# A change to a kernel

A Trainium2 kernel in Tile. Each change is traced through the code before it is run; then its result is given, and at the end why.

## The inputs

From the reference program:

~~~python
D_MODEL = 1024
BATCH = 1
SEQ = 256
DEPTH = 2
GRID_W = 64
CTX_LEN = 256
D_MIX = D_MODEL
N_HEADS_MLA = 8
QK_NOPE_DIM = 64
QK_ROPE_DIM = 32
QK_HEAD_DIM = QK_NOPE_DIM + QK_ROPE_DIM
V_HEAD_DIM = 64
Q_LORA_RANK = 384
KV_LORA_RANK = 256
D_ATTN = N_HEADS_MLA * V_HEAD_DIM
D_CONV = D_MIX // 4
CONV_WIDTH = 31
D_POOL = D_MIX // 4
POOL_WINDOWS = (2, 4, 8, 16)
POOL_GROUP_DIM = D_POOL // len(POOL_WINDOWS)
ROPE_THETA = 10000.0
Q_BLOCK = 128
OFF_Q = 0
OFF_KV = OFF_Q + Q_LORA_RANK
OFF_KR = OFF_KV + KV_LORA_RANK
OFF_CONV = OFF_KR + QK_ROPE_DIM
OFF_POOL = OFF_CONV + 2 * D_CONV
D_IN = OFF_POOL + D_POOL
N_GROUPS = 4
EXPERTS_PER_GROUP = 8
N_EXPERTS = N_GROUPS * EXPERTS_PER_GROUP
TOP_K_IN_GROUP = 2
D_EXPERT = D_MODEL // 4
LN_EPS = 1e-5
RMS_EPS = 1e-6
DEEPNORM_ALPHA = (2 * DEPTH) ** 0.25
DEEPNORM_BETA = (8 * DEPTH) ** -0.25
kernel_name = "hymba_mla_conformer_pool_hmoe_diffusion_trunk"
~~~

The reference program's inputs, by name, type and shape:

~~~text
x: float32 [1, 256, 1024]
c: float32 [1, 1024]
ctx: float32 [1, 256, 1024]
c_ctx: float32 [1024]
w_ada: float32 [2, 1024, 6144]
b_ada: float32 [2, 6144]
w_in: float32 [2, 1024, 1440]
g_q: float32 [2, 384]
w_uq: float32 [2, 384, 768]
g_kv: float32 [2, 256]
w_ukv: float32 [2, 256, 1024]
conv_w: float32 [2, 31, 256]
conv_b: float32 [2, 256]
conv_ln_g: float32 [2, 256]
conv_ln_b: float32 [2, 256]
pool_w: float32 [2, 4, 64, 64]
pool_scale: float32 [2, 256]
w_out: float32 [2, 1024, 1024]
ln1_g: float32 [2, 1024]
ln1_b: float32 [2, 1024]
w_router_group: float32 [2, 1024, 4]
b_router_group: float32 [2, 4]
w_router_expert: float32 [2, 1024, 32]
b_router_expert: float32 [2, 32]
w_gate: float32 [2, 32, 1024, 256]
w_up: float32 [2, 32, 1024, 256]
w_down: float32 [2, 32, 256, 1024]
ln2_g: float32 [2, 1024]
ln2_b: float32 [2, 1024]
~~~

## The kernel

This version passes the check below. Parts that the changes do not touch are left out, as marked.

~~~python
import math
from contextlib import ExitStack, nullcontext
import concourse.bass as bass
import concourse.tile as tile
from concourse import mybir
from concourse.bass import ds
from concourse._compat import with_exitstack
FT = mybir.dt.float32
FR = mybir.dt.float32r
BF = mybir.dt.bfloat16
I32 = mybir.dt.int32
AF = mybir.ActivationFunctionType
OP = mybir.AluOpType
AX = mybir.AxisListType
D = 1024
L = 2
# ... lines 17 to 21 left out
ALPHA = (2 * L) ** 0.25
# ... lines 23 to 27 left out
PA = (0, 1)
VP = (5, 7, 9)
# ... lines 30 to 42 left out
def trunk(ctx: ExitStack, tc: tile.TileContext, a, out, dbg=None, cap=CAP):
    nc = tc.nc
    V, S, G, T = nc.vector, nc.scalar, nc.gpsimd, nc.tensor
    MP = bass.MemoryType.PSUM
    def dump(name, ap):
        if dbg is not None and name in dbg:
            nc.gpsimd.dma_start(dbg[name], ap)
    per = ctx.enter_context(tc.tile_pool(name="per", bufs=1))
# ... lines 51 to 56 left out
    def in_src(l, which=(0, 1, 2)):
        w = a["w_in"][l].rearrange("(p j) c -> p j c", j=8)
        for k in which:
            n, c0 = "agp"[k], (672, 928, 1184)[k]
# ... lines 61 to 75 left out
    def out_src(l):
        w = a["w_out"][l].rearrange("(b p) c -> p b c", p=128)
        for hf in range(2):
            for bb in (1, 0):
                plan.append((("out", l, hf, bb), w[:, 4 * bb:4 * bb + 4, 512 * hf:512 * hf + 512], (4, 512)))
# ... lines 81 to 86 left out
    def exp_src(l):
        def piece(nm, key, pick):
            plan.append(((nm,) + key, lambda: expert(nm, l, pick), (2, 1024)))
# ... lines 90 to 95 left out
        for i in range(E // 2):
# ... lines 97 to 101 left out
            elif i + 1 == E // 2:
                if AHEAD[l]:
                    pair("wd", i - 1)
                for hf in range(2):
                    n = CUT[l][hf]
                    plan.append((("wd", l, 2 * i + hf), lambda hf=hf, i=i, n=n: [
# ... lines 108 to 110 left out
            if l == L - 1 and i == VP[1]:
                picked("g0")
                picked("g1")
            if l == L - 1 and i == VP[2]:
                picked("wd")
    for l in range(L):
# ... lines 117 to 131 left out
        uq_src(l)
        for key in ((0, 3), (0, 4), (0, 5)) if l == 0 else ((1, 4),):
            ada_src(*key)
        out_src(l)
        for sec in (1, 0) if l == 0 else (5,):
            ada_src(1, sec)
        exp_src(l)
# ... lines 139 to 145 stand in the diff
        pump()
    def pump():
        while issued[0] < len(plan) and free:
            key, src, shp = plan[issued[0]]
            if key == ("ada", 0, 0, 0):
                nc.sync.dma_start(misc[:, 1536:2191], a["ppack"][0])
            if key == ("ada", 0, 2, 0):
# ... lines 153 to 155 left out
            if callable(src):
                src = src()
                for k, w in enumerate(src):
# ... lines 159 to 162 left out
            live[key] = v, t
            issued[0] += 1
    def get(key):
        return live[key][0]
    def done(key):
        t = live.pop(key)[1]
        if not any(t is r for r in retired):
            free.append(t)
# ... lines 171 to 175 left out
    x = per.tile([128, 4, D], FT, name="x")
# ... lines 177 to 182 left out
    for k in range(RING):
        slot(per.tile([128, 2048], FT, name=f"ring{k}"))
# ... lines 185 to 188 left out
    def small(l):
        nc.scalar.dma_start(rw, a["rpack"][l])
# ... lines 191 to 193 left out
        P = {"gq": pk[:, 0:3], "gkv": pk[:, 3:5], "prm": pk[:, 5:75].rearrange("p (b k) -> p b k", b=2),
# ... lines 195 to 198 left out
    G.iota(iot, pattern=[[1, 512]], base=1, channel_multiplier=0, allow_small_or_imprecise_dtypes=True)
    tokid = per.tile([128, 4], FT, name="tokid")
    G.iota(tokid, pattern=[[128, 4]], base=1, channel_multiplier=1, allow_small_or_imprecise_dtypes=True)
    ident = per.tile([128, 128], FT, name="ident")
    V.tensor_scalar(ident, iot[:, :128], tokid[:, 0:1], None, op0=OP.is_equal)
# ... lines 204 to 210 left out
    S.activation(sg, cv, AF.Tanh, scale=0.5)
    V.scalar_tensor_tensor(sg, sg, 1.0, cv, op0=OP.add, op1=OP.mult)
# ... lines 213 to 215 left out
    G.iota(d4, pattern=[[-1, 4]], base=4, channel_multiplier=0, allow_small_or_imprecise_dtypes=True)
    d8 = per.tile([128, 8], FT, name="d8")
    G.iota(d8, pattern=[[-1, 8]], base=8, channel_multiplier=0, allow_small_or_imprecise_dtypes=True)
    caps = per.tile([128, 7], FT, name="caps")
    G.iota(caps, pattern=[[cap, 7]], base=cap, channel_multiplier=0, allow_small_or_imprecise_dtypes=True)
# ... lines 221 to 224 left out
    def big(tag, shape, dt, name):
        return per.tile(shape, dt, tag=tag, name=name, bufs=2 if tag == "w" else 1)
    def blocks(tags, n, m, dt, name):
        out_ = []
        for tag in tags.split():
            k = min(n - len(out_), (2048 if tag[0] == "c" or tag[2] == "a" else 1024) // m)
            if k > 0:
                t = big(tag, [128, k, m], dt, name)
                out_ += [t[:, i, :] for i in range(k)]
        return out_
    B0, B1, C0, C1 = "b0a b0d b0b", "b1a b1d b1b", "c0a c0b", "c1a c1b"
# ... lines 236 to 239 left out
    def ada_mm(l, sec, ps, j0, j1):
        k = PLACE[sec][1]
        for jq in range(j0, j1):
            w = get(("ada", l, sec, jq))
            for jj in range(2):
                j = 2 * jq + jj
                for q in range(4):
                    T.matmul(ps[32 * q:32 * q + 32, :256], scw[:, j, 6 - 2 * k:38 - 2 * k],
                             w[:, jj, q * 256:q * 256 + 256], start=(j == 0), stop=(j == 7),
                             skip_group_check=True, tile_position=(0, 32 * q))
# ... lines 250 to 258 left out
        ps = psum()
        ada_mm(l, sec, ps, 0, 4)
        ada_add(l, sec, ps)
    def ada_scales(l, rows, e):
        A = misc[:, 1024:1280]
# ... lines 264 to 267 left out
    def ada_rows(l, rows):
        A = misc[:, 1024:1280]
# ... lines 270 to 272 left out
        V.tensor_tensor(B, B, raw[l, 1], op=OP.add)
# ... lines 274 to 282 left out
    def row_to_all(dst, src, r, q0, nq, eng=None):
        v = src.rearrange("(q r) c -> r q c", r=32)[r:r + 1, q0:q0 + nq]
        (eng or nc.sync).dma_start(dst.rearrange("p (q c) -> p q c", q=nq), v.to_broadcast([128, nq, 256]))
# ... lines 286 to 291 left out
    def opening(l, P):
        hw = halved(P)
        cA, cB = ada_channels(*ada_rows(l, P["rows"]))
# ... lines 295 to 300 left out
    def mixing(l, P, norm):
        nq = 4 if l == 0 else 2
        NQ = 128 * nq
        ns = nq // 2
        with ExitStack() as cs:
            sb = cs.enter_context(tc.tile_pool(name=f"A{l}", bufs=1, reuse_waits="tile"))
            pp = cs.enter_context(tc.tile_pool(name=f"PA{l}", bufs=8, space=MP, reuse_waits="tile"))
# ... lines 308 to 311 left out
            def t2(dt, n=512):
                return sb.tile([128, n], dt, tag="t2", name="t2", bufs=T2[l])
# ... lines 314 to 349 left out
            if l:
                hw, cA, cB = P["hw"], P["cA"], P["cB"]
            def tokens_T(s_):
                cols = slice(256 * s_, 256 * s_ + 256)
                for jp in range(4):
# ... lines 355 to 369 left out
                    hh, hl = (hTt[n][k][:, j:j + 2, cols] for n in range(2))
                    hv = hf.rearrange("p (j c) -> p j c", j=2)
                    S.activation(hh, hv, AF.Copy)
                    (G if TL[s_][jp] == "G" else V).tensor_tensor(hl, hv, hh.bitcast(FT), op=OP.subtract)
# ... lines 374 to 392 left out
            if l == 0:
# ... lines 394 to 407 left out
                cA = channels(A0)
# ... lines 409 to 425 left out
                def gated(b, bias, half_):
                    th, pb = t2(FT), t2(FT)
                    for s in range(2):
                        cols = slice(256 * s, 256 * s + 256)
# ... lines 430 to 436 left out
                for j in range(8):
                    for s in range(2):
                        cols = slice(256 * s, 256 * s + 256)
# ... lines 440 to 461 left out
                cB = channels(B0_)
# ... lines 463 to 478 left out
                            (V if XTU[j] == "V" else G).tensor_scalar(x_, x_, cA[:, j, s:s + 1], cB[:, j, s:s + 1],
                                                                      op0=OP.mult, op1=OP.add)
# ... lines 481 to 567 left out
            def lowrank(nm, toks, width, pss, n0=0, n1=4):
                for n in range(n0, n1):
                    hh, jq = divmod(n, 2)
# ... lines 571 to 680 left out
            def k_pair(hp):
                ps = psum()
                cols = slice(128 * hp, 128 * hp + 128)
# ... lines 684 to 691 left out
            def q_pair(hp):
                w = get(("uq", l, hp // 2))
                wh, wl = wsplit(w[:, :, 256 * (hp % 2):256 * (hp % 2) + 256], 768)
                for e in range(2):
                    ps = psum()
                    cols = slice(128 * e, 128 * e + 128)
# ... lines 698 to 760 left out
            PS, PN, PT = {}, {}, {}
# ... lines 762 to 782 left out
            def softmax(h):
# ... lines 784 to 786 left out
                for t in range(nq):
                    s_, w_ = (PS[h][t], PN[h][t]) if t < 2 else (
# ... lines 789 to 856 left out
            def bc_row(src, r, dst=None):
                tl = dst or [t2(FT) for _ in range(2)]
                for hf in range(2):
                    row_to_all(tl[hf], src, r, 2 * hf, 2)
# ... lines 861 to 866 left out
            def router(A_, B_):
                cA, cB = ada_channels(A_, B_)
                wb = sb.tile([128, ns, 8, 36], FT, tag="wb", name="wb")
                onesf = t2(FT)[:, :128]
                G.memset(onesf, 1.0)
                for s in range(ns):
# ... lines 873 to 875 left out
                    for k, (w_, c) in enumerate(((wb[:, s], cA), (sh, cB))):
# ... lines 877 to 880 left out
                    sm_ = sb.tile([128, 72], FT, tag=f"sums{s}", name="sums")
                    S.activation(sm_[:, :36], ps[:, :36], AF.Copy)
                    V.tensor_tensor(sm_[:, 36:], ps[:, 36:72], P["brb"], op=OP.add)
                    wrs.append(wb[:, s])
                    sums.append(sm_)
                return cA, cB
# ... lines 887 to 892 left out
            for h in range(H):
# ... lines 894 to 906 left out
                if h == 5:
                    A_, B_ = ada_rows(l, rows)
                    dA = to_dram(A_, "dA")
            with tc.issue_after(kept_sm[H - 1].ins):
                cA, cB = router(A_, B_)
            if l:
                lg_ = [bc_row(a["rpack"][l, :, 2, :], r) for r in (LN2PG, LN2PB)]
                slot(big("k2", [128, 2048], FT, "slot"))
                for c in ("c0", "c1"):
                    slot(big(c + "b", [128, 2048], FT, "slot"))
                for n, (t, hf) in enumerate([(t, hf) for hf in range(2) for t in range(nq)]):
                        e = G if RES[n] == "G" else V
# ... lines 919 to 924 stand in the diff
                for t_ in lg1_:
                    for h_ in t_:
                        S.activation(h_, h_, AF.Copy, scale=ALPHA)
            if ns == 2:
                dB = to_dram(B_, "dB")
                kt2 = big("k2", [128, 4, 512], FT, "kt2")
                ga = [bc_row(dA, SC2 + s, [kt2[:, 2 * s + k, :] for k in range(2)]) for s in range(ns)]
                be = [bc_row(dB, SC2 + s) for s in range(ns)]
            st = sb.tile([128, 4, 2, 6], FT, tag="st", name="st")
            lg = per.tile([128, 4, 36], FT, tag="lg", name="lg")
            mvs, hTs = [], {}
            todo = [(1, s_, j) for s_ in ((1, 0) if l == 0 else (5,)) for j in range(4)]
            held = {}
            def fill_ada(n):
                for _ in range(min(n, len(todo))):
                    l_, s_, j = todo.pop(0)
                    if j == 0:
                        held[s_] = psum()
                    ada_mm(l_, s_, held[s_], j, j + 1)
            def rows_T(t):
                hTs[t] = big(("b1d", "b1b")[t % 2], [128, D], FT, "hT")
                for c in range(2):
                    ps = psum()
                    for k in range(4):
                        T.transpose(ps[:, k * 128:(k + 1) * 128], x[:, t, 4 * c + k::8], ident)
# ... lines 950 to 952 left out
                    else:
                        S.activation(o, ps, AF.Copy)
            def logits(t):
                s_, (rstd, nmr) = t // 2, mvs[t]
                ps = psum()
                for j in range(8):
                    T.matmul(ps[:, :36], hTs[t][:, 128 * j:128 * j + 128], wrs[s_][:, j, :36], start=(j == 0), stop=(j == 7))
                if l == 0:
                    V.tensor_tensor(lg[:, t, :], ps[:, :36], sums[s_][:, 36:], op=OP.add)
                    return
                off = sb.tile([128, 36], FT, tag="off", name="off", bufs=2)
                V.scalar_tensor_tensor(off, sums[s_][:, :36], nmr, sums[s_][:, 36:], op0=OP.mult, op1=OP.add)
                V.scalar_tensor_tensor(lg[:, t, :], ps[:, :36], rstd, off, op0=OP.mult, op1=OP.add)
            def merge(t, hf):
                cols = slice(hf * 512, (hf + 1) * 512)
                o = ops[hf][t] if hf else t2(FT)
                V.tensor_tensor(o, ops[hf][t], gate[t // 2][hf], op=OP.mult)
                V.scalar_tensor_tensor(x[:, t, cols], x[:, t, cols], ALPHA, o, op0=OP.mult, op1=OP.add)
            def stats(t):
                V.bn_stats(st[:, t, 1, :], x[:, t, 512:])
                mv = sb.tile([128, 4], FT, tag="mv", name="mv", bufs=4)
                stats_chain(st[:, t], mv[:, 0:2], mv[:, 2:3], mv[:, 3:4])
                mvs.append((mv[:, 2:3], mv[:, 3:4]))
                S.activation(x[:, t, :], x[:, t, :], AF.Identity, bias=mv[:, 3:4], scale=mv[:, 2:3])
# ... lines 977 to 985 left out
            for t in range(nq):
# ... lines 987 to 990 left out
            if l:
                for k in range(2):
                    slot(big("w", [128, 2048], FT, "slot"))
            if l:
                behind(nq)
            else:
                for t in range(nq):
                    merge(t, 1)
                    stats(t)
                rows_T(0)
                for t in range(nq):
                    fill_ada(FILL[l][t])
                    if t + 1 < nq:
                        rows_T(t + 1)
# ... lines 1005 to 1030 stand in the diff
            V.tensor_tensor(ahead, iot[:, None, 0:8].to_broadcast([128, 8, 8]), iot[:, 0:8, None].to_broadcast([128, 8, 8]),
                            op=OP.is_lt)
            def rt(shape, nm):
                n = math.prod(shape)
                v = scr[:, so[0]:so[0] + n]
                so[0] += n
                if len(shape) == 2:
# ... lines 1038 to 1041 left out
            def keep_(shape, nm, dt=FT):
                return per.tile([128] + shape, dt, tag=f"r_{nm}", name=nm)
# ... lines 1044 to 1051 left out
            V.tensor_tensor(gs, gl, r1.to_broadcast([128, nb, 4]), op=OP.subtract)
# ... lines 1053 to 1077 left out
            for t in range(nb):
                T.matmul(ps[:, t * 32:(t + 1) * 32], upper, Mv[:, t, :], start=True, stop=(t == 0),
                         skip_group_check=True)
                for t_ in range(t):
                    T.matmul(ps[:, t * 32:(t + 1) * 32], ones, Mv[:, t_, :], start=False, stop=(t_ == t - 1),
                             skip_group_check=True)
            for t in range(nb):
                T.matmul(ps[:, 128:160], ones, Mv[:, t, :], start=(t == 0), stop=(t == nb - 1),
                         skip_group_check=True)
            pos = keep_([nb, 32], "pos")
            V.scalar_tensor_tensor(pos, ps[:, :nb * 32].rearrange("p (b e) -> p b e", b=nb), 1.0, Mv,
                                   op0=OP.add, op1=OP.mult)
            g_ = big("b1d", [128, nb, 4, 64], FR, "g")
            hot0 = V.tensor_tensor(g_, iot[:, None, None, :64].to_broadcast([128, nb, 4, 64]),
                                   pos[:, :, 0:4, None].to_broadcast([128, nb, 4, 64]), op=OP.is_equal)
            g_ = g_.rearrange("p b s k -> p b (s k)")
            cnt = keep_([32], "cnt")
            V.tensor_copy(cnt, ps[:, 128:160])
# ... lines 1096 to 1104 left out
            V.tensor_tensor(dm, m[1], m[0], op=OP.subtract)
# ... lines 1106 to 1116 left out
            C = keep_([nb, 4, 8], "C")
            G.tensor_tensor(C, g1b, c8[:, :, None, :].to_broadcast([128, nb, 4, 8]), op=OP.mult)
            info = keep_([nb, 16, 6], "info", FR)
            Cp = C.rearrange("p b g (i s) -> p b (g i) s", s=2)
            G.tensor_copy(info[:, :, :, 0], tokid[:, :nb, None].to_broadcast([128, nb, 16]))
            G.tensor_scalar(info[:, :, :, 5], tokid[:, :nb, None].to_broadcast([128, nb, 16]), -NONE - 1.0, None, op0=OP.add)
            G.tensor_copy(info[:, :, :, 1:3], Cp)
            last_info = G.tensor_tensor(info[:, :, :, 3:5], Cp, info[:, :, :, 1:3].bitcast(FT), op=OP.subtract)
            dump(f"C{l}", C.rearrange("p b g e -> p b (g e)"))
            dump(f"pos{l}", pos)
            fill_ada(8)
            with tc.issue_after(hot0.ins):
                for s_ in held:
                    ada_add(1, s_, held[s_])
            if l:
                dA = to_dram(ada_scales(l, rows, V), "dA")
                retired.extend(early)
                slot(cr[:, 0:2048])
                slot(misc[:, 0:2048])
            if l:
                with tc.issue_after(last_info.ins):
                    for t in range(nq):
                        for hf in range(2):
# ... lines 1140 to 1147 stand in the diff
        with ExitStack() as cs:
            sb = cs.enter_context(tc.tile_pool(name=f"M{l}", bufs=1, reuse_waits="tile"))
            pp = cs.enter_context(tc.tile_pool(name=f"PM{l}", bufs=1, space=MP, reuse_waits="tile"))
            def pbank(tag):
                return pp.tile([128, 512], FT, tag=tag, name=tag, bufs=2)
            def gu_bank():
                return pp.tile([128, 512], FT, tag="gu", name="gu", bufs=2)
            def rt(shape, nm, dt=FT):
                return sb.tile([128] + shape, dt, tag=f"r_{nm}", name=nm)
            if last:
                XTS = [big(b, [128, 4, 256], FT, "xt") for b in ("b0b", "b1b")]
            else:
                xt_ = big("w", [128, 8, 256], FT, "xt")
                XTS = [xt_[:, 0:4, :], xt_[:, 4:8, :]]
            GT, IW, XT, O, kept = {}, {}, {}, {}, {}
            if last:
                lnb = sb.tile([128, 2, 512], FT, tag="lnb", name="lnb")
            wv = sb.tile([128, 1, 1024], FT, tag="wv", name="wv") if last else big("b0a", [128, 1, 1024], FT, "wv")
            def onehot(posv, n, tag="g"):
                g = sb.tile([128, nb, n, 64], FR, tag=tag, name=tag, bufs=1)
                V.tensor_tensor(g, iot[:, None, None, :64].to_broadcast([128, nb, n, 64]),
                                posv[:, :, :, None].to_broadcast([128, nb, n, 64]), op=OP.is_equal)
                return g.rearrange("p b s k -> p b (s k)")
            def slots(key, g, c0, infov, gt=None):
                pi = pbank("y")
                for t in range(nb):
                    T.matmul(pi[:, :6], g[:, t, c0:c0 + 128], infov[:, t, :], start=(t == 0), stop=(t == nb - 1))
                own = key == "o"
                iw = sb.tile([128, 8], FT, tag="iwo" if own else "iw", name="iw", bufs=1 if own else 6)
                S.activation(iw[:, :6], pi[:, :6], AF.Copy)
                IW[key] = iw
                if own:
                    placed(key, gt)
            def placed(key, gt=None):
                own, iw = key == "o", IW[key]
                V.tensor_tensor(iw[0:64, 6:7], iw[0:64, 1:2], iw[0:64, 3:4], op=OP.add)
                V.tensor_tensor(iw[64:128, 6:7], iw[64:128, 2:3], iw[64:128, 4:5], op=OP.add)
                if gt is None:
                    gt = sb.tile([128, nb * 128], FR, tag="gto" if own else "gt", name="gt", bufs=1 if own else 4)
                V.tensor_scalar(gt, iot[:, :nb * 128], iw[:, 0:1], None, op0=OP.is_equal)
                GT[key] = gt
            def fetch_v():
                ix = sb.tile([128, 1], I32, tag="ix", name="ix", bufs=2)
                V.tensor_scalar(ix, IW["o"][:, 5:6], NONE, None, op0=OP.add)
                G.indirect_dma_start(out=kept["xo"], out_offset=None, in_=h2d[:, :],
                                     in_offset=bass.IndirectOffsetOnAxis(ap=ix[0:64, 0:1], axis=0),
                                     bounds_check=128 * nb - 1, oob_is_err=False)
            def fetch(q):
                for k in range(2):
                    ix = sb.tile([128, 1], I32, tag="ix", name="ix", bufs=2)
                    V.tensor_scalar(ix, IW[2 * q + k][:, 5:6], NONE, None, op0=OP.add)
# ... lines 1199 to 1222 stand in the diff
                        j = 2 * part + jj
                        sc_, sh_ = (m[:, j, SC2:SC2 + 1] for m in mod)
                        if jj:
                            S.activation(o_[:, jj], i_[:, jj], AF.Identity, bias=sh_, scale=sc_)
                        else:
                            kept["x"] = V.tensor_scalar(o_[:, jj], i_[:, jj], sc_, sh_, op0=OP.mult, op1=OP.add)
                elif part % 2:
                    S.activation(o_, i_, AF.Copy)
                else:
                    V.tensor_copy(o_, i_)
            def half(gu, xt, o0, ws, h):
                for j in range(4 * h, 4 * h + 4):
                    for s in range(2):
                        T.matmul(gu[64 * s:64 * s + 64, :].rearrange("p (g c) -> p g c", g=2),
                                 xt[h][:, j % 4, o0 + 64 * s:o0 + 64 * s + 64],
                                 ws[s].rearrange("p g (j c) -> p g j c", j=4)[:, :, j % 4, :],
                                 start=(j == 0), stop=(j == 7), skip_group_check=True, tile_position=(0, 64 * s))
            def hidden(gu):
                th = sb.tile([128, 256], FT, tag="th", name="th", bufs=1)
                hd = sb.tile([128, 256], FT, tag="hd", name="hd", bufs=1)
                S.activation(th, gu[:, 0:256], AF.Tanh, scale=0.5)
                V.scalar_tensor_tensor(hd, th, 1.0, gu[:, 0:256], op0=OP.add, op1=OP.mult)
                kept["last"] = V.tensor_tensor(hd, hd, gu[:, 256:512], op=OP.mult)
                return hd
            def turn(hd):
                ps = pbank("y")
                for k in range(2):
                    T.transpose(ps[:, k * 128:k * 128 + 128], hd[:, k::2], ident)
                return ps[:, :256].rearrange("p (k c) -> p k c", k=2)
            def hid_T(hd, tag="ht"):
                ht = sb.tile([128, 512], FT, tag="g", name="ht", bufs=1)[:, :256] if tag == "g" else \
                    sb.tile([128, 256], FT, tag="ht", name="ht", bufs=1)
                ht = ht.rearrange("p (k c) -> p k c", k=2)
                S.activation(ht, turn(hd), AF.Copy)
                return ht
            def by_rows(*ws):
                return lambda s_, k, c, n: ws[s_][:, k, c:c + n]
            def by_cuts(*ws):
                return lambda s_, k, c, n: ws[c // 512][:, 2 * (c % 512 // n) + s_, k * n:k * n + n]
            def weighted(key, ps, oh, ol):
                w = IW[key][:, 6:7]
                S.activation(oh, ps, AF.Copy, scale=w)
                V.scalar_tensor_tensor(ol, ps, w, oh.bitcast(FT), op0=OP.mult, op1=OP.subtract)
            def down(key, ht, ws, oh, ol, cuts=(512, 512), tags=("d", "d")):
                for hf in range(2):
                    n = cuts[hf]
                    for c in range(512 * hf, 512 * hf + 512, n):
                        ps = pbank(tags[hf])
                        for k in range(2):
                            for s in range(2):
                                T.matmul(ps[64 * s:64 * s + 64, :n], ht[:, k, 64 * s:64 * s + 64],
                                         ws(s, k, c, n), start=(k == 0), stop=(k == 1),
                                         skip_group_check=True, tile_position=(0, 64 * s))
                        weighted(key, ps[:, :n], oh[:, c:c + n], ol[:, c:c + n])
            def scatter(t, items, gates, eng=G, halves=(0, 1), cuts=((0, 512),)):
                m = len(items)
                for hf, (c0, n) in [(hf, cut) for hf in halves for cut in cuts]:
                    cols = slice(hf * 512 + c0, hf * 512 + c0 + n)
                    ps = pbank("y")[:, :n]
                    for i, key in enumerate(items):
                        for k in range(2):
                            r, c = (slice(0, 128), cols) if key != "o" else (slice(64 * hf, 64 * hf + 64), slice(0, 512))
                            T.matmul(ps, GT[key][r, t * 128:(t + 1) * 128], O[key][k][r, c],
                                     start=(i == 0 and k == 0), stop=(i == m - 1 and k == 1))
                    tm = sb.tile([128, 512], FT, tag="tm", name="tm", bufs=3)[:, :n]
                    V.tensor_tensor(tm, ps, gates[t // 2][hf][:, c0:c0 + n], op=OP.mult)
                    eng.tensor_tensor(x[:, t, cols], x[:, t, cols], tm, op=OP.add)
            NP = E // 2
# ... lines 1291 to 1298 stand in the diff
                tl = [tl[:, k, :] for k in range(2)]
                for k, t_ in enumerate(tl):
                    row_to_all(t_, dA, G2 + k * (ns - 1), 2 * k * (2 - ns), n, nc.gpsimd if last else None)
                v = [t_[:, 512 * hf:512 * hf + 512] for t_ in tl for hf in range(ns)]
                return [v[2 * s_:2 * s_ + 2] for s_ in range(ns)]
            if last:
                g2 = gate2()
            else:
# ... lines 1307 to 1317 stand in the diff
            novf, novi = rt([1], "novf"), rt([1], "novi", I32)
            V.tensor_tensor(ov, cnt[:, :, None].to_broadcast(ov.shape), caps[:, None, :ov.shape[2]].to_broadcast(ov.shape),
                            op=OP.is_gt)
            V.tensor_reduce(novf, ov.rearrange("p a b -> p (a b)"), op=OP.add, axis=AX.X)
            V.tensor_copy(novi, novf)
            nov = nc.values_load(novi[0:1, 0:1], min_val=0, max_val=(256 * nb) // cap)
            rem, posr = rt([32], "rem"), rt([nb, 32], "posr")
            def left():
                V.tensor_scalar(rem, cnt, -float(cap), None, op0=OP.add)
                V.tensor_scalar(posr, pos, -float(cap), None, op0=OP.add)
            def number(ei):
                return nc.values_load(ei[0:1, 0:1], min_val=0, max_val=E - 1)
            def pick():
                e1, mx1, ei, d32 = rt([32], "e1"), rt([1], "mx1"), rt([1], "ei", I32), rt([32], "d32")
                V.tensor_scalar(d32, iot[:, 0:32], -1.0, 33.0, op0=OP.mult, op1=OP.add)
                V.tensor_reduce(mx1, rem, op=OP.max, axis=AX.X)
                V.tensor_scalar(e1, rem, mx1, None, op0=OP.is_equal)
                V.tensor_tensor(e1, e1, d32, op=OP.mult)
                V.tensor_reduce(mx1, e1, op=OP.max, axis=AX.X)
                V.tensor_scalar(e1, e1, mx1, None, op0=OP.is_equal)
                V.tensor_scalar(mx1, mx1, -1.0, 32.0, op0=OP.mult, op1=OP.add)
                V.tensor_copy(ei, mx1)
                return e1, ei
            def take(e1, own=""):
                eb = e1[:, None, :].to_broadcast([128, nb, 32])
                t32, pv2, w_ = rt([nb, 32], "t32"), rt([nb, 2], "pv2" + own), rt([nb, 1], "wt")
                inf = rt([nb, 6], "inf" + own, FR)
                V.tensor_tensor(t32, posr, eb, op=OP.mult)
                for k in range(2):
                    V.tensor_reduce(pv2[:, :, k], t32, op=OP.add, axis=AX.X)
                V.tensor_tensor(t32, C.rearrange("p b g e -> p b (g e)"), eb, op=OP.mult)
                V.tensor_reduce(w_[:, :, 0], t32, op=OP.add, axis=AX.X)
                for k in (0, 5):
                    V.tensor_scalar(inf[:, :, k], tokid[:, :nb], -NONE - 1.0 if k else 0.0, None, op0=OP.add)
                for k in (1, 2):
                    V.tensor_copy(inf[:, :, k:k + 1], w_)
                for k in (3, 4):
                    V.tensor_tensor(inf[:, :, k:k + 1], w_, inf[:, :, 1:2].bitcast(FT), op=OP.subtract)
                V.scalar_tensor_tensor(rem, e1, -float(cap), rem, op0=OP.mult, op1=OP.add)
# ... lines 1357 to 1365 stand in the diff
                        T.matmul(gu[64 * s:64 * s + 64, 0:256], XT["v"][h][:, j, :], w[:, s - ss[0], 256 * j:256 * j + 256],
                                 start=(h == 0 and j == 0), stop=(h == 1 and j == 3), skip_group_check=True,
                                 tile_position=(0, 64 * s))
            def pass_hidden(gu):
                hd = sb.tile([128, 256], FT, tag="xv", name="hd")
                S.activation(hd[:64], gu[:64, 0:256], AF.Tanh, scale=0.5)
                V.scalar_tensor_tensor(hd[:64], hd[:64], 1.0, gu[:64, 0:256], op0=OP.add, op1=OP.mult)
                S.activation(hd[64:], gu[64:, 0:256], AF.Copy)
                return hd
            def pass_T(hd):
                ps = turn(hd)
                ht = sb.tile([128, 2, 128], FT, tag="go", name="ht", bufs=1)
                S.activation(ht[:, :, 64:], ps[:, :, 64:], AF.Copy)
                V.tensor_tensor(ht[:, :, :64], ps[:, :, :64], ht[:, :, 64:], op=OP.mult)
                return ht
            def pass_down(ps, ht, wd, ks=(0, 1)):
                for k in ks:
                    for s in range(2):
                        T.matmul(ps[64 * s:64 * s + 64, :], ht[:, k, :64], wd[:, k - ks[0], 512 * s:512 * s + 512],
                                 start=(k == 0), stop=(k == 1), skip_group_check=True, tile_position=(0, 64 * s))
                return ps
            def pass_out(ps, oh, ol):
                weighted("o", ps, oh[:, 0:512], ol[:, 0:512])
                O["o"] = (oh, ol)
            def xv_rows():
                xv = sb.tile([128, 8, 64], FT, tag="xv", name="xv")
                XT["v"] = [xv[:, 0:4, :], xv[:, 4:8, :]]
            def further(n0):
                with tc.If(nov > n0):
                    oh, ol = (big(b, [128, D], FR, "ov") for b in ("b0d", "b1d"))
                    if n0:
                        gates, gt = g2, None
                    else:
# ... lines 1399 to 1405 stand in the diff
                            row_to_all(g, dA, G2 + s_, 0, 4)
                        gates = [[g[:, 512 * hf:512 * hf + 512] for hf in range(2)] for g in gates]
# ... lines 1408 to 1417 stand in the diff
                            nc.gpsimd.dma_start(wv.rearrange("p a (j c) -> p (a j) c", c=src.shape[2]), src)
                            return wv
                        gu = gu_bank()
                        for h in range(2):
                            for s in range(2):
                                pass_half(gu, weights(f"g{h}", s), h, (s,))
# ... lines 1424 to 1428 left out
                        for t in range(nb):
                            scatter(t, ("o",), gates)
# ... lines 1431 to 1436 left out
            def pair_slots(q):
                for k in range(2):
                    slots(2 * q + k, g_, 128 * k, info[:, :, 2 * q + k, :])
            def pair_places(q):
                for k in range(2):
                    placed(2 * q + k)
            units = []
            def scatters(n):
                for _ in range(min(n, len(units))):
                    t, hf, keys = units.pop(0)
                    scatter(t, keys, g2, halves=(hf,))
            steps = {}
            def step(i, place, f):
                steps.setdefault((i, place), []).append(f)
# ... lines 1451 to 1453 left out
            def one_pass():
                def v_in():
                    pass_in(*taken)
                    fetch_v()
                def v_hidden():
# ... lines 1459 to 1462 left out
                    kept["hd"] = pass_hidden(gu)
                def v_T():
                    kept["ht"] = pass_T(kept["hd"])
                def v_out():
                    ps = pass_down(pbank("d"), kept["ht"], get(("wd", "v")))
                    pass_out(ps, ohs[(VP[2] + 1) % 3], ols[(VP[2] + 1) % 3])
                    done(("wd", "v"))
                step(VP[0], "end", v_in)
                step(VP[1], "end", v_hidden)
# ... lines 1472 to 1488 stand in the diff
            if last:
                with tc.issue_after(kept["x"].ins):
                    left()
                    e1_, ei_ = pick()
                extra.append(number(ei_))
                taken = take(e1_, "o")
            further(1 if last else 0)
# ... lines 1496 to 1513 stand in the diff
            fetch(1)
            g_ = hot(2)
            for i in range(NP):
                q, odd = divmod(i, 2)
                more = q + 1 < NP // 2
                if i == NP - 2 and not last:
                    retired.extend(more_)
                es = (2 * i, 2 * i + 1)
                gu = gu_next
                if i and (i + 1 < NP or not AHEAD[l]):
                    hd = hidden(part_half(gu, i, 1))
# ... lines 1525 to 1531 stand in the diff
                else:
                    scatters(2)
                run(i, "hidden")
                ht = hid_T(hd) if i + 1 < NP or not AHEAD[l] else ht_
                run(i, "turned")
                if i + 1 < NP:
                    gu_next = part_half(gu_bank(), i + 1, 0)
                    if i + 2 == NP and AHEAD[l]:
                        hd = hidden(part_half(gu_next, i + 1, 1))
                        scatters(8)
                        ht_ = hid_T(hd, "g")
                if odd:
                    scatters(nb // 2)
                    feed(3)
                    if q + 2 < NP // 2:
                        pair_slots(q + 2)
                        fetch(q + 2)
                        if q + 3 < NP // 2:
                            g_ = hot(q + 3)
# ... lines 1551 to 1558 left out
                if not odd:
                    scatters(2 * ns - 2)
                    feed(0, 1)
                    scatters(2 * ns - 2)
                elif more:
                    pair_places(q + 1)
                if i == 0 and not last:
                    residual()
                    g2 = gate2()
# ... lines 1568 to 1570 left out
                if i == NP // 2 and not last:
                    following.update(small(1))
                    with tc.issue_after(kept["last"].ins):
                        following.update(opening(1, following))
            order.close()
            if last:
                fw = big("w", [128, 2, D], FT, "fw")
                for k, r in enumerate((LN2G, LN2B)):
                    row_to_all(fw[:, k, :], a["rpack"][l, :, 2, :], r, 0, 4)
# ... lines 1580 to 1583 left out
            assert st.shape[2] == D // sn
            mv = per.tile([128, 4, 4], FT, tag="mvx", name="mvx")
            for u in TAIL[l]:
                t, c0, e = int(u[0]), int(u[1]) * sn, {"V": V, "G": G}[u[2]]
                hf = c0 // 512
                n = CUT[l][hf]
                scatter(t, (NP - 2, NP - 1), g2, eng=e, halves=(hf,), cuts=((c0 % 512, n),))
# ... lines 1591 to 1594 left out
            if last:
                for t in range(nb):
                    for hf in range(2):
                        cols = slice(hf * 512, (hf + 1) * 512)
# ... lines 1599 to 1615 left out
    for l in range(L):
        if dbg is not None and "stop" in dbg and dbg["stop"] <= 2 * l:
            return
        P = following if l else small(l)
# ... lines 1620 to 1722 left out
~~~

## The check

Each version is built for the chip and then run in the instruction-level simulator with its race detector on. The run must end, and the outputs must be finite and agree with the reference within bounds. A version can fail by a data race, a semaphore race, a deadlock, NaN or inf, wrong values, a read of memory that it has not written, or a refusal by the build. The simulator fills memory that was never written with NaN and refuses most reads of bytes that still belong to an earlier tile. Tile gives a tile its slot at its first write; tiles of one tag take their slots in the order in which the code first writes them, while other ready work may be reordered; a deadlock over slots is found when the kernel is built.

## Change 1, to the kernel above

~~~diff
--- before.py
+++ after.py
@@ -139,7 +139,7 @@
     if dbg is not None:
         import builtins
         builtins.PLAN = [p[0] for p in plan]
-    issued, live = [0], {}
+    issued, live, more_ = [0], {}, []
     free, retired, extra = [], [], []
     def slot(t):
         free.append(t)
@@ -919,6 +919,10 @@
                         xs = x[:, t, hf * 512:(hf + 1) * 512]
                         e.tensor_tensor(xs, xs, lg_[0][hf], op=OP.mult)
                         e.tensor_tensor(xs, xs, lg_[1][hf], op=OP.add)
+            else:
+                more_.extend(big(c, [128, 2048], FT, "slot") for c in ("c1a", "c1b"))
+                for t_ in more_:
+                    slot(t_)
             gate = [bc_row(dA, G1 + s) for s in range(ns)]
             if l:
                 lg1_ = [bc_row(a["rpack"][l, :, 2, :], r, [t_[:, :512], t_[:, 512:]]) for t_, r in zip(lg1t, (LN1G, LN1B))]
@@ -1005,26 +1009,29 @@
                     if t + 1 < nq:
                         logits(t)
             logits(nq - 1)
-            h2h, h2l = (blocks(b, nq, D, FR, "h2") for b in (C0, C1))
-            if ns == 2:
-                h2_ = blocks("b0d b0b b0a", nq, D, FT, "hn")
+            h2 = blocks("c0a c0b", nq, D, FT, "h2") if ns == 2 else [x[:, t, :] for t in range(nq)]
             h2d = dr.tile([128 * nq, D], FT, tag=f"h2d{l}", name="h2d")
-            def exact(t):
-                h2 = x[:, t, :]
+            if l:
+                XG = big("c0a", [128, 2, D], FT, "xg")
+                XG = [XG[:, k, :] for k in range(2)]
+            else:
+                XG = [big(b, [128, D], FT, "xg") for b in ("b0b", "b1b")]
+            def token_rows(t):
                 if ns == 2:
-                    h2 = h2_[t]
                     for hf in range(2):
                         cols = slice(hf * 512, (hf + 1) * 512)
-                        V.tensor_tensor(h2[:, cols], x[:, t, cols], ga[t // 2][hf], op=OP.mult)
-                        (G if t in PA else V).tensor_tensor(h2[:, cols], h2[:, cols], be[t // 2][hf], op=OP.add)
-                nc.scalar.dma_start(h2d[128 * t:128 * t + 128, :], h2)
-                hh, hl = (v[t].rearrange("p (j c) -> p j c", j=8) for v in (h2h, h2l))
-                h2 = h2.rearrange("p (c j) -> p j c", j=8)
-                S.activation(hh, h2, AF.Copy)
-                (G if t or l else V).tensor_tensor(hl, h2, hh.bitcast(FT), op=OP.subtract)
+                        V.tensor_tensor(h2[t][:, cols], x[:, t, cols], ga[t // 2][hf], op=OP.mult)
+                        (G if t in PA else V).tensor_tensor(h2[t][:, cols], h2[t][:, cols], be[t // 2][hf], op=OP.add)
+                nc.scalar.dma_start(h2d[128 * t:128 * t + 128, :], h2[t])
             fill_ada(FILL[l][-1])
             for t in range(nq):
-                exact(t)
+                token_rows(t)
+            for k in range(2):
+                G.memset(XG[k], 0.0)
+            if l == 0:
+                more_.extend(big(c, [128, 2048], FT, "slot") for c in ("c0a", "c0b"))
+                for t_ in more_[2:]:
+                    slot(t_)
             nb = nq
             scr, so = t2(FT), [0]
             ahead = sb.tile([128, 8, 8], FT, tag="ahead", name="ahead")
@@ -1140,8 +1147,8 @@
                             xs = x[:, t, hf * 512:(hf + 1) * 512]
                             G.tensor_tensor(xs, xs, lg1_[0][hf], op=OP.mult)
                             G.tensor_tensor(xs, xs, lg1_[1][hf], op=OP.add)
-        return h2h, h2l, h2d, (cA, cB), pos, cnt, C, info, dA, g_
-    def moe(l, h2h, h2l, h2d, mod, pos, cnt, C, info, dA, g_):
+        return XG, h2d, (cA, cB), pos, cnt, C, info, dA, g_
+    def moe(l, XG, h2d, mod, pos, cnt, C, info, dA, g_):
         last = l == L - 1
         nb = 4 if l == 0 else 2
         ns = nb // 2
@@ -1199,24 +1206,18 @@
                     G.indirect_dma_start(out=XG[k], out_offset=None, in_=h2d[:, :],
                                          in_offset=bass.IndirectOffsetOnAxis(ap=ix[:, 0:1], axis=0),
                                          bounds_check=128 * nb - 1, oob_is_err=False)
-            def gather(key, g, n, part):
+            def gather(key, n, part):
                 if key != "v":
                     XT[key] = XTS
                 ps = pbank("x")
                 for jj in range(2):
                     j = 2 * part + jj
-                    if g is None and key == "v":
+                    if key == "v":
                         T.transpose(ps[:, 256 * jj:256 * jj + 64], kept["xo"][:, j::8], ident[0:64, 0:64])
                         continue
-                    if g is None:
-                        for k in range(2):
-                            o = 256 * jj + 128 * k
-                            T.transpose(ps[:, o:o + 128], XG[k][:, j::8], ident)
-                        continue
-                    for t in range(nb):
-                        for k, h2 in enumerate((h2h, h2l)):
-                            T.matmul(ps[:, jj * 256:jj * 256 + n], h2[t][:, 128 * j:128 * j + 128], g[:, t, :n],
-                                     start=(t == 0 and k == 0), stop=(t == nb - 1 and k == 1), skip_group_check=True)
+                    for k in range(2):
+                        o = 256 * jj + 128 * k
+                        T.transpose(ps[:, o:o + 128], XG[k][:, j::8], ident)
                 o_, i_ = XT[key][part // 2][:, 2 * (part % 2):2 * (part % 2) + 2, :n], ps.rearrange("p (j c) -> p j c", j=2)[:, :, :n]
                 if ns == 1:
                     for jj in range(2):
@@ -1291,8 +1292,8 @@
             def residual():
                 for t in range(nb):
                     xs = x[:, t, :]
-                    V.tensor_tensor(xs, xs, r_[0], op=OP.mult)
-                    V.tensor_tensor(xs, xs, r_[1], op=OP.add)
+                    V.scalar_tensor_tensor(xs, xs, ALPHA, r_[0], op0=OP.mult, op1=OP.mult)
+                    V.scalar_tensor_tensor(xs, r_[1], ALPHA, xs, op0=OP.mult, op1=OP.add)
             def gate2():
                 n = 2 * ns
                 tl = lnb if last else big("k2", [128, 2, D], FT, "lnb")
@@ -1307,11 +1308,10 @@
                 r_ = big("k2", [128, 2, D], FT, "lnb")
                 r_ = [r_[:, k, :] for k in range(2)]
                 for t_, r in zip(r_, (LN1G, LN1B)):
-                    row_to_all(t_, a["rpack"][l, :, 2, :], r, 0, 4, nc.scalar)
-                    S.activation(t_, t_, AF.Copy, scale=ALPHA)
+                    row_to_all(t_, a["rpack"][l, :, 2, :], r, 0, 4, nc.gpsimd)
             if not last:
-                more_ = [big("w", [128, 2048], FT, "slot")]
-                slot(more_[0])
+                more_.append(big("w", [128, 2048], FT, "slot"))
+                slot(more_[-1])
             def hot(q):
                 return onehot(pos[:, :, 4 * q:4 * q + 4], 4)
             ov = sb.tile([128, 32, (128 * nb) // cap - 1], FT, tag="xv", name="ov")
@@ -1357,9 +1357,7 @@
                 V.scalar_tensor_tensor(posr, eb, -float(cap), posr, op0=OP.mult, op1=OP.add)
                 return pv2, inf
             def pass_in(pv2, inf, gt=None):
-                go = onehot(pv2, 2, "go")
-                slots("o", go, 0, inf, gt)
-                return go
+                slots("o", onehot(pv2, 2, "go"), 0, inf, gt)
             def pass_half(gu, w, h, ss=(0, 1)):
                 for j in range(4):
                     for s in ss:
@@ -1399,7 +1397,7 @@
                         gt = big("b1a", [128, nb * 128], FR, "gv")
                         left()
                         residual()
-                        V.memset(r_[0], 1.0)
+                        V.memset(r_[0], 1.0 / ALPHA)
                         V.memset(r_[1], 0.0)
                         gates = [big(b, [128, 1024], FT, "gv") for b in ("b0b", "b1b")]
                         for s_, g in enumerate(gates):
@@ -1408,10 +1406,11 @@
                     with tc.For_i(0, nov - n0, 1):
                         e1, ei = pick()
                         ev = number(ei)
-                        go = pass_in(*take(e1), gt)
+                        pass_in(*take(e1), gt)
+                        fetch_v()
                         xv_rows()
                         for part in range(4):
-                            gather("v", go, 64, part)
+                            gather("v", 64, part)
                         def weights(nm, k):
                             src = expert(nm, l, lambda w_: w_[ds(ev, 1)])
                             src = src[k] if len(src) == 2 else src[0][:, k:k + 1]
@@ -1472,17 +1471,21 @@
                 step(VP[2], "hidden", v_T)
                 step(VP[2], "end", v_out)
                 for k in range(4):
-                    step(VP[0] + 1 + k // 2, ("hidden", "turned")[k % 2], lambda k=k: gather("v", None, 64, k))
+                    step(VP[0] + 1 + k // 2, ("hidden", "turned")[k % 2], lambda k=k: gather("v", 64, k))
                     step(VP[2] + 1, ("hidden", "turned")[k % 2],
                          lambda k=k: scatter(k // 2, ("o",), g2, halves=(k % 2,)))
             order = ExitStack()
             order.enter_context(tc.manual_schedule(engines={mybir.EngineType.PE}))
+            pair_slots(0)
+            fetch(0)
+            pair_places(0)
             for part in range(4):
-                gather(0, g_, 256, part)
+                gather(0, 256, part)
                 if part == 1:
                     gu_next = part_half(gu_bank(), 0, 0)
-            pair_slots(0)
-            pair_places(0)
+            kept["xo"] = big("c1a", [128, D], FT, "xo")[0:64, :] if last else XG[0][0:64, :]
+            if last:
+                G.memset(kept["xo"], 0.0)
             g_ = hot(1)
             hd = hidden(part_half(gu_next, 0, 1))
             order.close()
@@ -1496,18 +1499,6 @@
             if last:
                 xv_rows()
                 one_pass()
-            if last:
-                XG = big("c0a", [128, 2, D], FT, "xg")
-                XG = [XG[:, k, :] for k in range(2)]
-                kept["xo"] = big("c1a", [128, D], FT, "xo")[0:64, :]
-                G.memset(kept["xo"], 0.0)
-            else:
-                XG = [big(b, [128, D], FT, "xg") for b in ("b0b", "b1b")]
-                more_ += [big(c, [128, 2048], FT, "slot") for c in ("c0a", "c0b", "c1a", "c1b")]
-                for t_ in more_[1:]:
-                    slot(t_)
-            for k in range(2):
-                G.memset(XG[k], 0.0)
             ohs, ols = (blocks(b, 3, D, FR, "O") for b in ("b0d b0a", "b1d b1a"))
             order.enter_context(tc.manual_schedule(engines={mybir.EngineType.PE}))
             pair_slots(1)
@@ -1525,7 +1516,7 @@
                 def feed(*parts):
                     if more:
                         for part in parts:
-                            gather(q + 1, None, 256, part)
+                            gather(q + 1, 256, part)
                 if more and odd:
                     feed(2)
                     scatters(2 - ns)
~~~

### Trace

1. Diff in order.
- `more_` is now created with `issued, live`.
- In `mixing`, layer 0 takes "c1a" and "c1b" as weight slots before `gate`.
- `h2h`/`h2l` go. `h2` sits in "c0a c0b" for layer 0 and is `x` itself for layer 1. `XG` is created in `mixing`: "b0b","b1b" for layer 0, "c0a" for layer 1.
- `exact` becomes `token_rows`, followed by memsets of `XG`; "c0a","c0b" become slots in layer 0.
- `mixing` returns `XG` and `moe` takes it.
- `gather` loses its matmul branch.
- `residual` folds ALPHA in; `r_` rows arrive unscaled over gpsimd; `more_` gets the "w" slot.
- `pass_in` returns nothing.
- `further` memsets `r_[0]` to `1.0 / ALPHA` and calls `fetch_v()` per pass.
- Steps call the shorter `gather`. Before part 0 stand `pair_slots(0)`, `fetch(0)`, `pair_places(0)`. `kept["xo"]` is set before `further`.
- The old `XG` and slot allocation after `further` is removed.

2. Token rows, layer 0. `blocks("c0a c0b", 4, 1024, ...)`: a c tag gives k = min(4, 2048//1024) = 2, then min(2, 2) = 2. That is four rows of 1024, enough for `h2[t]`, t = 0..3. Each is written by V from `x` times `ga[t // 2][hf]`, shifted by V or G, then sent to `h2d[128*t : 128*t+128]`. Layer 1 has nq = 2 and sends `x[:, t, :]`. Every row of `h2d` (512 or 256) is written before `fetch(0)`, and bounds_check is 128*nb - 1. Is the DRAM read ordered after the writes? The Trainium skill says DMAs on different queues are unordered without a completion semaphore. Here `h2d` is a tile of `dr`, so its accesses are tracked and waits are generated.

3. Residual arithmetic. The old form was x*(ALPHA*g) + ALPHA*b. The new first line gives (x*ALPHA)*g, and the second (b*ALPHA) + that. Equal up to rounding. After `further` has used it, `r_[0]` = 1/ALPHA and `r_[1]` = 0, so the later `residual()` at i == 0 gives x*ALPHA/ALPHA + 0 = x. Both operands are fp32 in SBUF with an immediate scalar, which is legal on V.

4. First gather. `gather(0, 256, 0)` transposes `XG[k][:, j::8]`, a [128,128] block, into `ps[:, o:o+128]` with o = 0, 128, 256, 384, which fills one 2 KiB bank exactly. j = 0,1 for part 0 and 6,7 for part 3. The PE order is manual: `pair_slots(0)` puts its matmuls ahead, `fetch(0)` reads `IW[0]` and `IW[1]`, then the transposes come. No transpose precedes the matmuls its data needs. `slots` and `fetch` are defined above and read `XG` from the parameter, so the name is bound.
Rows out of bounds are not fetched. Does that leave NaN? `G.memset(XG[k], 0.0)` in `mixing` closes it.

5. Tenants of the tags of `XG` in layer 0. Before it, "b1b" holds `hT` of t = 1 and 3, last read by `logits(nq - 1)`, which stands before the memset. Good on the entry side. The exit side depends on who next takes "b0b" and "b1b" while `XG` is still wanted. `XTS` in layer 0 is "w" and `wv` is "b0a", so neither does. `ohs`/`ols` take b0d, b0a, b1d, b1a, again neither.

6. Next candidate: `further`. Layer 0 calls `further(1 if last else 0)` with last False, so n0 = 0. The body is built whatever `nov` will be. `if n0:` is false, so the else branch is traced: `gt = big("b1a", ...)`, `left()`, `residual()`, the two memsets, then
`gates = [big(b, [128, 1024], FT, "gv") for b in ("b0b", "b1b")]`
and `row_to_all(g, dA, G2 + s_, 0, 4)` writes each. `big` gives `bufs=2 if tag == "w" else 1`, so "b0b" has one slot and so has "b1b".

7. Does `XG` finish before that write? Accessors of the "b0b" tile `XG[0]` in program order: memset in `mixing`; `fetch(0)`; gathers of parts 0..3; then, after the first write of `gates[0]`, inside the For_i, `fetch_v()` with `out=kept["xo"]`. In layer 0 `kept["xo"]` is `XG[0][0:64, :]`. Then `gather("v", 64, part)` transposes `kept["xo"]`. After the If, `fetch(1)` writes `XG[0]` and `XG[1]`, and `feed` reads them, then `fetch(q + 2)` for later q. `XG[1]` in "b1b" is likewise still needed by `fetch(1)` onwards.

8. Consequence. A slot passes on only when the earlier tile is released, and the release depends on all its accessors. So the write of `gates[0]` waits for the release of `XG[0]`, which waits for `fetch_v()` in the loop, `fetch(1)` and the last gather. Those follow in the program: the scatter in the loop needs `gates`, and `fetch(1)` lies outside the If, which is scheduled as one unit and cannot be interleaved with it. Could `fetch(1)` run before the If? It writes the `XG` tile that `fetch_v` and the in-block transposes also use, so it is ordered behind the block. The circle is closed: `gates` needs `XG` free, and `XG` needs the block containing `gates` to finish.

9. Was this present before? In the passing text `XG` was created after `further(1 if last else 0)`, so `gates` came first in "b0b"/"b1b" and was dead at the end of the If. The removed block is exactly what kept the two apart. Within the loop it read tokens through `h2h`/`h2l` matmuls, with no staging tile.

10. Layer 1: `XG` is "c0a" and `kept["xo"]` "c1a". n0 = 1 takes `gates, gt = g2, None`, so no such claim arises. "ov" uses b0d and b1d; the `g_` of `mixing` in b1d has its last use in `pair_slots(0)`, before `hot(1)`. No clash.

11. Weight slots. "c1a","c1b" enter the pool earlier, and the rotation of plan pieces changes. Whether a `more_` slot holds a layer 1 piece past i = NP - 2 depends on `RING` and on left out lines of `exp_src`; this stays open and is not needed. The last readers of the earlier "c1a" tenants also lie in left out lines.

12. Weighing. Arithmetic, transposes, DRAM coverage and memsets hold up. The slot circle on "b0b" and "b1b" in layer 0 exists on every schedule, and a deadlock over slots is found when the kernel is built, before any value is computed. It outranks the open question of step 11, which would fail in the same way. The forecast is a deadlock reported at build, at the first write of `gates` in `further(0)`.

Verdict before the run: it deadlocks (chance of passing: 4 in 100).

### Result

The version deadlocked.

~~~text
DeadlockException: Deadlock detected!
Tile info_5973 (needed by I-5974, InstTensorCopy from kernel.py::1128) is waiting for a slot of tag 'r_info' of pool 'per' (bufs=1); all of that tag's slots are held by info_2275.
Tile c1a_4412 (needed by I-4415, InstMemset from kernel.py::349) is waiting for a slot of tag 'c1a' (without tag= or offset=, a tile's tag is its name) of pool 'per' (bufs=1); all of that tag's slots are held by slot_1760.
Tile g_2636 (needed by I-2637, InstTensorTensor from kernel.py::1175) is waiting for a slot of tag 'g' (without tag= or offset=, a tile's tag is its name) of pool 'M0' (bufs=1); all of that tag's slots are held by g_2390.
Tile c0a_4410 (needed by I-4414, InstMemset from kernel.py::348) is waiting for a slot of tag 'c0a' (without tag= or offset=, a tile's tag is its name) of pool 'per' (bufs=1); all of that tag's slots are held by slot_2209.
Tile gv_2426 (needed by I-2409, BassTileConditionalBlock from kernel.py::1392) is waiting for a slot of tag 'b1b' of pool 'per' (bufs=1); all of that tag's slots are held by xg_2158.
Tile lnb_2693 (needed by I-2694, InstDMACopy from kernel.py::285) is waiting for a slot of tag 'k2' of pool 'per' (bufs=1); all of that tag's slots are held by lnb_2292.
If the tiles on a line above must be live at the same time, raise bufs= for their tag or give some of them another tag.
  line 1710, in kernel: with tile.TileContext(nc) as tc:
~~~

## Trying a fix

Step 8 found it. The `BassTileConditionalBlock` line names `gv_2426`, waiting for tag 'b1b', `bufs=1`, held by `xg_2158`, that is `XG[1]`. `gates` needs another home; the gate pair fills 'b1a' once `gt` uses one of the four 'gt' slots.

~~~diff
--- before.py
+++ after.py
@@ -1395,10 +1395,11 @@
                         gates, gt = g2, None
                     else:
-                        gt = big("b1a", [128, nb * 128], FR, "gv")
+                        gt = sb.tile([128, nb * 128], FR, tag="gt", name="gt", bufs=4)
                         left()
                         residual()
                         V.memset(r_[0], 1.0 / ALPHA)
                         V.memset(r_[1], 0.0)
-                        gates = [big(b, [128, 1024], FT, "gv") for b in ("b0b", "b1b")]
+                        gv = big("b1a", [128, 2, D], FT, "gv")
+                        gates = [gv[:, k, :] for k in range(2)]
                         for s_, g in enumerate(gates):
                             row_to_all(g, dA, G2 + s_, 0, 4)
~~~

The block no longer asks for 'b0b' or 'b1b', so `XG` may live across it. Two 'gt' slots are taken by `pair_places(0)`, leaving one for `gt`, which is released before pair 1 is placed. 'b1a' holds 2048 elements, exactly the two gates, so no space is added. The main risk is step 11: an earlier `more_` slot may still hold a piece for layer 1 and bring back the 'c0a' or 'c1a' lines. Chance of passing: 72 in 100.

The patched version passed the check.

The run confirms that the build now orders every instruction and that the outputs agree; the patched version was not run on a chip. The patch cures the fault and keeps the early `XG`. The forecast's "leaving one for `gt`" is false: `pair_places(0)` takes two of four slots, so two are left. The tie added is small: the block now shares the "gt" rotation. One gate could instead sit beside `gt` in "b1a" and the other beside `wv` in "b0a", if each two are views of one tile; that was not run.

## Why change 1 failed

The rule is Tile's: a slot passes on only when its tile is released, and an `If` is scheduled as one unit, with all that its branches claim. In the passing kernel `XG` was first written after `further(...)`, when `gates` was dead, so the two sets of tiles followed each other in the same tags. Here `XG` is written before the block that claims its slots and is still used after it: the block waits for the release of `XG`, and the last uses of `XG` wait for the block.

On a chip. The build stops while the instructions are being ordered, so no program exists and nothing reaches a chip.

The trace in hindsight. The forecast was right, and by the right cause. Steps 6 to 9 decided it: the second claim on "b0b" and "b1b", the later uses of `XG`, and the removed allocation after `further`.

Step 4 says that `slots` and `fetch` read `XG`; only `fetch` uses it, as the target of its DMA. Step 8 argues the order of `fetch(1)` from the tile that `fetch_v` also uses, which is `XG[0]` in "b0b". `XG[1]`, the tile that the message names, is not touched inside the block. `fetch(1)` is held behind the block by other ties: `pair_slots(1)` takes banks of tag "y" and `fetch(1)` takes tiles of tag "ix", the block takes tiles of both tags first, and tiles of one tag are first written in code order. Step 12 puts the stop at the first write of `gates`; the message puts it at the conditional block that contains it.

Step 11 rested on left-out lines. The patched version leaves the early "c1a" and "c1b" slots as they are and passes the check, so they bring no deadlock of their own.

To carry over. When a tile's first write is moved ahead of a Tile `If` and its uses continue in or after it, list every tag that the block's branches claim, including those built but seldom taken, and check that each still has at least one slot for what the branches claim of it, not counting slots held by another tile that is used in or after the block.
